# A change to a kernel

A Trainium2 kernel in raw Bass. Each change is traced through the code before it is run; then its result is given, and at the end why.

## The inputs

From the reference program:

~~~python
D_MODEL = 1024
BATCH = 1
SEQ = 512
DEPTH = 1
A_HEADS = 8
A_HEAD_DIM = 128
A_WIDTH = A_HEADS * A_HEAD_DIM
IDX_HEADS = 8
IDX_DIM = 64
TOPK_MAX = 256
Q_BLOCK = 64
B_HEADS = 8
B_KEY_DIM = 128
B_VAL_DIM = 128
B_QK_WIDTH = B_HEADS * B_KEY_DIM
B_V_WIDTH = B_HEADS * B_VAL_DIM
CONV_WIDTH = 4
CHUNK = 64
ROPE_THETA = 500000.0
ROPE_FRACTION = 4
EPS = 1e-6
SPLIT_SIZES = (A_WIDTH, A_WIDTH, A_WIDTH, A_WIDTH,
               IDX_HEADS * IDX_DIM, IDX_DIM, IDX_HEADS,
               B_QK_WIDTH, B_QK_WIDTH, B_V_WIDTH, B_V_WIDTH, B_HEADS, B_HEADS,
               D_MODEL, D_MODEL)
D_IN = 4 * A_WIDTH + IDX_HEADS * IDX_DIM + IDX_DIM + IDX_HEADS + 2 * B_QK_WIDTH + 2 * B_V_WIDTH + 2 * B_HEADS + 2 * D_MODEL
kernel_name = "hybrid_dsa_gdn_gated_merge_block"
_drawn_inputs = setup_inputs
def setup_inputs(seed: int = 0) -> dict:
    key = jax.random.key(seed)
    ks = jax.random.split(key, 20)
    nrm = jax.random.normal
    d = D_MODEL
    conv_ch = 2 * B_QK_WIDTH + B_V_WIDTH
    dt = jnp.exp(jax.random.uniform(ks[10], (DEPTH, B_HEADS), minval=np.log(1e-3), maxval=np.log(1e-1)))
    return {
        "x": nrm(ks[0], (BATCH, SEQ, d), jnp.float32),
        "c": nrm(ks[1], (BATCH, d), jnp.float32),
        "positions": (jnp.arange(SEQ, dtype=jnp.int32)[None, :]
                      + jax.random.randint(ks[2], (BATCH, 1), 0, 1024, dtype=jnp.int32)),
        "w_ada": nrm(ks[3], (DEPTH, d, 3 * d), jnp.float32) * (0.5 * d ** -0.5),
        "b_ada": nrm(ks[4], (DEPTH, 3 * d), jnp.float32) * 0.01,
        "pre_norm_gain": 1.0 + 0.05 * nrm(ks[5], (DEPTH, d), jnp.float32),
        "post_norm_gain": 1.0 + 0.05 * nrm(ks[6], (DEPTH, d), jnp.float32),
        "w_in": nrm(ks[7], (DEPTH, d, D_IN), jnp.float32) * d ** -0.5,
        "idx_k_ln_gain": 1.0 + 0.05 * nrm(ks[8], (DEPTH, IDX_DIM), jnp.float32),
        "idx_k_ln_bias": 0.02 * nrm(ks[9], (DEPTH, IDX_DIM), jnp.float32),
        "dn_conv_w": nrm(ks[11], (DEPTH, CONV_WIDTH, conv_ch), jnp.float32) * CONV_WIDTH ** -0.5,
        "dn_a_log": jnp.log(jax.random.uniform(ks[12], (DEPTH, B_HEADS), minval=1.0, maxval=16.0)),
        "dn_dt_bias": dt + jnp.log(-jnp.expm1(-dt)),
        "dn_norm_gain": 1.0 + 0.05 * nrm(ks[13], (DEPTH, B_VAL_DIM), jnp.float32),
        "w_a_out": nrm(ks[14], (DEPTH, A_WIDTH, d), jnp.float32) * A_WIDTH ** -0.5,
        "w_b_out": nrm(ks[15], (DEPTH, B_V_WIDTH, d), jnp.float32) * B_V_WIDTH ** -0.5,
        "w_o": nrm(ks[16], (DEPTH, d, d), jnp.float32) * d ** -0.5,
    }
def setup_inputs(seed=0):
    import zlib
    import numpy as np
    out = dict(_drawn_inputs(seed))
    spreads = {}
    factors = {'b_ada': 3.62, 'idx_k_ln_gain': 4.176, 'idx_k_ln_bias': 6.978, 'dn_norm_gain': 2.752}
    for name, (base, spread) in spreads.items():
        noise = np.random.default_rng([zlib.crc32(name.encode()), seed]).standard_normal(out[name].shape)
        drawn = base * np.exp(spread * noise) if base else spread * noise
        out[name] = __import__('jax').numpy.asarray(drawn.astype(out[name].dtype))
    for name, factor in factors.items():
        out[name] = (out[name] * factor).astype(out[name].dtype)
    return out
~~~

## The kernel

This version passes the check below. Parts that the changes do not touch are left out, as marked.

~~~python
from contextlib import ExitStack
import numpy as np
import concourse.bass as bass
from concourse import mybir
ALU = mybir.AluOpType
ACT = mybir.ActivationFunctionType
AX_X = mybir.AxisListType.X
F32 = mybir.dt.float32
F32R = mybir.dt.float32r
BF16 = mybir.dt.bfloat16
I32 = mybir.dt.int32
P = 128
D = 1024
S = 512
KT = D // P
NT = S // P
HEADS = 8
HD = 128
IDX_HEADS, IDX_DIM = 8, 64
TOPK = min(256, S // 4)
CONV = 4
# ... lines 22 to 41 left out
R_CONV, R_GAIN, R_BADA, R_C = 0, CONV * 24, CONV * 24 + 8, CONV * 24 + 24
# ... lines 43 to 47 left out
N_FIRST = 5
GROUPS = 5
# ... lines 50 to 63 left out
OUT_TURN = (Q_OUT - N_FIRST) % RING
OUT_SLOTS = ([slice(0, 2), slice(2, 4)], [slice(1, 3), slice(0, 4, 3)], [slice(2, 4), slice(0, 2)],
             [slice(0, 4, 3), slice(1, 3)])[OUT_TURN]
FIRST_BANK = (1 - (Q_OUT - 1 - N_FIRST)) % PROJ_BANKS
OUT_COLS = [P * (n ^ 1 if OUT_TURN % 2 == 1 and n // 2 % 2 == (OUT_TURN == 1) else n) for n in range(8)]
N_ROUNDS = 4 * (Q_OUT - N_FIRST)
def begins(kind, h):
    return 4 * (UNITS.index((kind, h)) - N_FIRST)
# ... lines 72 to 108 left out
    at = C_FREQ
# ... lines 110 to 118 left out
        self.sem, self.steps, self.made = sem, list(steps), 0
        assert len(set(self.steps)) == len(self.steps)
    def at(self, step, h=0):
        return self.sem, h * len(self.steps) + (self.steps.index(step) + 1)
    def inc(self, step):
        assert self.steps[self.made % len(self.steps)] == step, (step, self.steps[self.made % len(self.steps)])
        self.made += 1
        return self.sem, 1
# ... lines 127 to 129 left out
def program(nc, ctx, x, positions, first_cols, w_mod, w_gate, b_gate, post_gain, w_first, w_units, cst_in, cols_in, out):
# ... lines 131 to 144 left out
    pcol = place("pcol", [P, 2, P])
# ... lines 146 to 155 left out
    h_hi = place("h_hi", [P, KT, S], F32R)
    h_lo = place("h_lo", [P, KT, S], F32R)
# ... lines 158 to 163 left out
    L = place("L", [P, HEADS, NT, P])
# ... lines 165 to 229 left out
    x_res = place("x_res", [P, NT, D], at=where["h_hi"])
    out_sb = place("out_sb", [P, NT, D], at=where["h_lo"])
# ... lines 232 to 234 left out
    first_hi = place("first_hi", [P, KT, N_FIRST, P], F32R, at=where["L"])
    first_lo = place("first_lo", [P, KT, N_FIRST, P], F32R, at=where["L"] + KT * N_FIRST * P * 4)
    mod_rows = place("mod_rows", [P, GROUPS, KT, 2 * P], at=where["diag"])
    first_raw = place("first_raw", [P, FIRST_RAW, N_FIRST, P], at=where["diag"] + GROUPS * KT * 2 * P * 4)
# ... lines 239 to 251 left out
    ps = ctx.enter_context(nc.psum_tensor("ps", [P, 8, S], F32))
    def bank(b):
        return ps[:, b, :]
# ... lines 255 to 265 left out
    G, GC, GL, BETA, EGC, EKD, EGL, NBEGC, HBETA, TMP, NBETA, NGC = range(12)
# ... lines 267 to 274 left out
    L_BANK = [6, 7, 3, 4]
    GRAM_BANK = [5, 6, 7, 4, 5, 5, 5, 5]
# ... lines 277 to 280 left out
    def pcol_at(n, h):
        return pcol[:, 0, n + h:n + h + 1]
# ... lines 283 to 290 left out
    def steps(name, names):
        return Steps(sem(name), names)
    s_rows, s_ident, s_cst, s_cols, s_pos, s_bc, s_xres, s_out = (sem(n) for n in (
        "rows_loaded", "identity_loaded", "constants_loaded", "columns_loaded", "positions_loaded", "gate_rows_loaded",
        "residual_loaded", "output_stored"))
    s_x = [sem(f"x_loaded{i}") for i in range(NT)]
    s_mod = [[sem(f"w_ada_loaded{g}_{n}") for n in range(2)] for g in range(GROUPS)]
    s_first = [sem(f"first_weights_loaded{n}") for n in range(FIRST_RAW)]
    s_raw = [sem(f"weights_loaded{s}") for s in range(RING)]
    s_gct, s_zero = sem("decay_rows_stored"), sem("inverse_tiles_zeroed")
    s_low = [sem(f"key_decay_loaded{h}") for h in range(HEADS)]
    s_pb = sem("query_decay_loaded")
    s_turned, s_kodd = sem("index_rows_gathered"), sem("odd_key_rows_loaded")
    s_back = [sem(f"index_rows_returned{n}") for n in range(4)]
    s_lst = [sem(f"lower_stored{h}") for h in range(HEADS)]
    s_blk = [sem("lower_blocks_loaded0"), sem("lower_blocks_loaded1")]
    s_inv = [sem("inverse_stored0"), sem("inverse_stored1")]
    s_pair = [sem("pairs_loaded0"), sem("pairs_loaded1")]
    s_corner = [sem("corners_stored0"), sem("corners_stored1")]
# ... lines 310 to 322 stand in the diff
    small_act = steps("small_act", ["smT", "tanh", "ab", "na", "ln", "gcT", "egc", "egl", "ekd", "kE", "kO"])
    small_dve = steps("small_dve", ["sm", "mu", "mus", "cent", "csq", "var", "iw", "z", "az", "kd0", "kd1", "beta", "sp1", "sp", "g",
                                    "gc", "ngc", "dkd", "nbeta", "hbeta", "nbegc", "kx", "ksh", "kss", "kcc", "kE"])
    small_pool = steps("small_pool", ["ms", "rstd"])
    iq_act = steps("iq_act", ["q"])
    iq_dve = steps("iq_dve", ["sh", "ss", "ad"])
    iq_pool = steps("iq_pool", ["cc"])
    LOGITS = [(2 * n + b, qt) for n in range(IDX_HEADS // 2) for qt in (1, 2, 3) for b in range(2)]
    logit_pe = steps("logit_pe", [f"l{hd}_{qt}" for hd, qt in LOGITS])
    logit_act = steps("logit_act", [f"r{hd}_{qt}" for hd, qt in LOGITS])
    logit_dve = steps("logit_dve", [f"s{hd}_{qt}" for hd, qt in LOGITS]
                      + [f"{a}{qt}" for qt in (1, 2, 3) for a in ("tril", "fill")] + ["m0"])
    top_dve = steps("top_dve", [f"{a}{t}" for t in (0, 1, 2) for a in ("max", "take")])
    ga_act = steps("ga_act", ["t"])
    key_act = steps("key_act", ["tap", "tanh"])
# ... lines 338 to 354 left out
    solve_pe = steps("solve_pe", ["kT", "Z32", "dU32", "qk", "ssq", "Z64", "T32", "vT", "dU64"])
    solve_act = steps("solve_act", ["kd", "ssq", "T32", "vb"])
# ... lines 357 to 367 left out
    attend_act = steps("attend_act", ["Vt", "e0", "e1", "e2", "e3", "pc0", "pc1", "pc2", "pc3", "hi"])
# ... lines 369 to 377 left out
    norm_dve = steps("norm_dve", [f"{a}{t}" for a in "AB" for t in range(NT)]
                     + [f"{a}{t}" for t in range(NT) for a in ("C", "x0", "x1")])
# ... lines 380 to 388 left out
    def bank_of(q):
        if PROJ_BANKS <= q < N_FIRST:
            return q
        return ((q - N_FIRST if q >= N_FIRST else q) + FIRST_BANK) % PROJ_BANKS
    def before_in_bank(q):
        return q - PROJ_BANKS if q >= N_FIRST + PROJ_BANKS else q - N_FIRST
    def slot_of(q):
        return (q - N_FIRST) % RING
    def unit_bank(kind, h):
        return bank_of(UNITS.index((kind, h)))
# ... lines 399 to 402 left out
    def _(sp):
        sp.dma_start(pos_i[:], positions).then_inc(s_pos, 16)
        sp.dma_start(cols[:], cols_in).then_inc(s_cols, 16)
        for i in range(NT):
# ... lines 407 to 409 left out
            elif i == 1:
                sp.dma_start(pcol[:], first_cols).then_inc(s_rows, 16)
        def conditioning(k):
            if k >= GROUPS:
                sp.wait_ge(*pro_pe.at(f"mod{k - GROUPS}"))
            for n in range(2):
                half = slice(n * KT // 2, (n + 1) * KT // 2)
                sp.dma_start(mod_rows[:, k % GROUPS, half, :], w_mod[k, :, half, :]).then_inc(s_mod[k % GROUPS][n], 16)
# ... lines 418 to 424 left out
        def load(q):
            if q >= N_FIRST + RING:
                sp.wait_ge(lo_made, q - N_FIRST - RING + 1)
            sp.dma_start(raw[:, slot_of(q), :, :], w_units[q - N_FIRST]).then_inc(s_raw[slot_of(q)], 16)
# ... lines 429 to 456 left out
        def pair_part(ap, h, row, col, rows, n):
            return bass.AP(ap.tensor, ap.offset + h * NT * TILE + row * P + col, [[2 * STEP, 64], [P, rows], [1, n]])
# ... lines 459 to 513 left out
        for q in range(N_FIRST, N_FIRST + RING):
            load(q)
            if q == N_FIRST:
                sp.dma_start(cst[:, 1:, :], cst_in[:, 1:, :]).then_inc(s_cst, 16)
        for r in range(-5, N_ROUNDS + 8):
            if (r - 3) % 4 == 0 and N_FIRST + RING <= (r - 3) // 4 + N_FIRST + 6 < len(UNITS):
                load((r - 3) // 4 + N_FIRST + 6)
# ... lines 521 to 555 left out
            if r in (2, 10, 38, 42):
                clear(((2, 10, 38, 42).index(r),))
            for k in range(KT):
                if r == R_MIX[1] + 6 * k:
                    gate_weights(k)
            if r == R_MIX[1] + 6 * KT + 4:
                gate_rows()
            if r == R_MIX[7] + 6:
                unit_ready(sp, "GB", KT - 1)
                sp.dma_start(x_res[:], x.rearrange("(i p) d -> p i d", p=P)).then_inc(s_xres, 16)
        for t in range(NT):
            for n in range(2):
                sp.wait_ge(*norm_dve.at(f"x{n}{t}"))
                sp.dma_start(out[blk(t), n * S:(n + 1) * S], out_sb[:, t, n * S:(n + 1) * S]).then_inc(s_out, 16)
        sp.wait_ge(s_out, 16 * 2 * NT)
# ... lines 571 to 587 stand in the diff
                if k == 0:
                    pe.wait_ge(hi_made, q - N_FIRST + 1)
                    pe.wait_ge(lo_made, q - N_FIRST + 1)
                pe.matmul(out_ap, w_hi[:, slot, k, :], rhs_hi(k), start=(k == 0), stop=False)
                pe.matmul(out_ap, w_hi[:, slot, k, :], rhs_lo(k), start=False, stop=False)
                mm = pe.matmul(out_ap, w_lo[:, slot, k, :], rhs_hi(k), start=False, stop=(k == KT - 1))
                if k == KT - 1:
                    mm.then_inc(unit_done, 1)
        def h_rhs(k):
            return h_hi[:, k, :]
        def hl_rhs(k):
            return h_lo[:, k, :]
        def part(r):
            q, quarter = r // 4 + N_FIRST, r % 4
            kind = UNITS[q][0]
# ... lines 603 to 616 left out
        pe.wait_ge(s_ident, 16)
        pe.wait_ge(*pro_dve.at("rowsI"))
        for n in range(2):
            for i in range(NT):
                pe.transpose(ps[0:2 * N_AFREQ, 2 * n, blk(i)], rexp[:, n, i, 0:2 * N_AFREQ], ident)
                mm = pe.transpose(ps[:, 2 * n + 1, blk(i)], rexp[:, n, i, 2 * N_AFREQ:], ident)
        mm.then_inc(*pro_pe.inc("tables"))
        def turn(k):
            if k == 0:
                pe.wait_ge(*pro_dve.at(f"xn{NT - 1}"))
            if k >= 2:
                pe.wait_ge(*pro_act.at(f"h{k - 2}"))
            for i in range(NT):
                mm = pe.transpose(ps[:, 6 + k % 2, blk(i)], x_sb[:, i, blk(k)], ident)
            mm.then_inc(*pro_pe.inc(f"x{k}"))
# ... lines 632 to 637 stand in the diff
                               start=True, stop=True)
            mm.then_inc(*pro_pe.inc(f"mod{k}"))
# ... lines 640 to 652 stand in the diff
                for i in range(NT):
                    mm = pe.transpose(ps[:, 6, i * P:i * P + N_SMALL], smT[0:N_SMALL, blk(i)], ident[0:N_SMALL, 0:N_SMALL])
                mm.then_inc(*small_pe.inc("smT"))
            elif r == R_DECAY:
                pe.wait_ge(s_cst, 16)
                pe.wait_ge(*small_dve.at("g"))
                g_all = gsc[:, G, :, :].rearrange("p i h -> p (i h)")
                pe.matmul(ps[:, 6, 0:NT * HEADS], triu, g_all, start=True, stop=True).then_inc(*small_pe.inc("gc"))
                pe.matmul(ps[:, 6, NT * HEADS:2 * NT * HEADS], ones, g_all, start=True, stop=True).then_inc(
                    *small_pe.inc("gl"))
                for i in range(NT):
                    mm = pe.matmul(ps[0:HEADS, 7, blk(i)], gsc[:, G, i, :], triu, start=True, stop=True)
                mm.then_inc(*small_pe.inc("gcT"))
            elif r == R_IKEY - 2:
                pe.wait_ge(*small_dve.at("kd1"))
# ... lines 668 to 671 left out
        def logits(r):
            for m, (hd, qt) in enumerate(LOGITS):
# ... lines 674 to 681 left out
                if m % 2 == 0 and m >= 4:
                    pe.wait_ge(*logit_dve.at("s{}_{}".format(*LOGITS[m - 3])))
                n = (qt + 1) * P
                rows = slice(64 * (hd % 2), 64 * (hd % 2) + 64)
                pe.matmul(ps[:, L_BANK[m % 4], 0:n], iq[rows, hd // 2, blk(qt)], kpad[rows, hd % 2, 0:n], start=True,
                          stop=True).then_inc(*logit_pe.inc(f"l{hd}_{qt}"))
# ... lines 688 to 699 left out
        def solve(h, rel):
# ... lines 701 to 709 left out
            elif rel == 7:
# ... lines 711 to 715 left out
                for i in range(NT):
                    mm = pe.matmul(packed(bank(3))[:, i], L[:, h, i, :], odd_blocks(U[:, par])[:, i], start=True, stop=True)
                mm.then_inc(*solve_pe.inc("Z32"))
            elif rel == 9:
                pe.wait_ge(*solve_dve.at("Z32", h))
                pe.wait_ge(s_T, (h + 1) * 16)
                for i in range(NT):
                    mm = pe.matmul(packed(bank(3))[:, i], T[:, i, :], odd_blocks(Zs[:])[:, i], start=True, stop=True)
# ... lines 724 to 730 left out
            elif rel == 10:
# ... lines 732 to 737 left out
                mm.then_inc(*solve_pe.inc("ssq"))
# ... lines 739 to 747 left out
            elif rel == 12:
                pe.wait_ge(*v_dve.at("s", h))
                pe.wait_ge(*solve_act.at("ssq", h))
# ... lines 751 to 842 left out
        def gate_sum():
            pe.wait_ge(*gate_dve.at(f"g{KT - 1}"))
            pe.wait_ge(*attend_act.at("pc3", HEADS - 1))
            for n in range(2):
                mm = pe.matmul(bank(3 + n), ones, gate[:, n * S:(n + 1) * S], start=True, stop=True)
# ... lines 848 to 865 left out
        for g in range(4):
            pair = OUT_SLOTS[g % 2]
            pe.wait_ge(hi_made, Q_OUT - N_FIRST + 2 * g + 2)
            pe.wait_ge(lo_made, Q_OUT - N_FIRST + 2 * g + 2)
# ... lines 870 to 892 left out
    def _(act):
        def split(q):
            slot = slot_of(q)
            act.wait_ge(s_raw[slot], ((q - N_FIRST) // RING + 1) * 16)
            if q - RING >= Q_OUT + 2:
                act.wait_ge(*norm_pe.at(f"A{NT - 1}"))
            elif q >= N_FIRST + RING:
                act.wait_ge(unit_done, q - RING + 1)
            act.activation(w_hi[:, slot], raw[:, slot], ACT.Copy).then_inc(hi_made, 1)
        def first_split(k):
            act.wait_ge(s_first[k % FIRST_RAW], (k // FIRST_RAW + 1) * 16)
            act.activation(first_hi[:, k], first_raw[:, k % FIRST_RAW], ACT.Copy).then_inc(*pro_act.inc(f"wh{k}"))
        act.wait_ge(*pro_dve.at("clampc"))
        act.activation(rsc[:], rred[:], ACT.Sin).then_inc(*pro_act.inc("sin"))
        for i in range(NT):
            act.wait_ge(s_x[i], 16)
# ... lines 909 to 916 stand in the diff
            act.activation(tab_sin[0:rows, t, :], ps[0:rows, t, :], ACT.Copy,
                           scale=cols[0:rows, C_SIGN + t:C_SIGN + t + 1]).then_inc(*pro_act.inc(name))
        for t, (rows, name) in enumerate(((2 * N_AFREQ, "cosA"), (P, "cosI"))):
            act.activation(tab_cos[0:rows, t, :], ps[0:rows, 2 + t, :], ACT.Copy).then_inc(*pro_act.inc(name))
        for k in range(KT):
            act.wait_ge(*pro_pe.at(f"x{k}"))
            act.wait_ge(*pro_dve.at(f"scale{k}"))
            if k >= 2:
                act.wait_ge(*pro_pool.at(f"lo{k - 2}"))
            act.activation(h_f32[:, k % 2, :], ps[:, 6 + k % 2, :], ACT.Identity, bias=small_cols[:, 8 + k:9 + k],
# ... lines 927 to 932 stand in the diff
                split(N_FIRST + k - 6)
        def small(r):
            if r == 0:
                unit_ready(act, "S", 0)
                act.activation(smT[0:N_SMALL, :], ps[0:N_SMALL, bank_of(0), :], ACT.Copy).then_inc(*small_act.inc("smT"))
            elif r == 1:
                act.wait_ge(*small_dve.at("sm"))
                act.activation(gsc[:, TMP, :, :], sm[:, :, SM_BETA:SM_BETA + HEADS], ACT.Tanh, scale=0.5).then_inc(
                    *small_act.inc("tanh"))
                act.wait_ge(*small_dve.at("az"))
                act.activation(gsc[:, EGC, :, :], gsc[:, EKD, :, :], ACT.Exp, scale=-1.0).then_inc(*small_act.inc("ab"))
                act.wait_ge(s_rows, 16)
                act.activation(small_cols[:, 48:56], pcol[:, 1, R2_ALOG:R2_ALOG + HEADS], ACT.Exp).then_inc(*small_act.inc("na"))
            elif r == 3:
                act.wait_ge(*small_dve.at("sp1"))
                act.activation(gsc[:, EGC, :, :], gsc[:, EGC, :, :], ACT.Ln).then_inc(*small_act.inc("ln"))
            elif r == R_DECAY:
                act.wait_ge(*small_pe.at("gcT"))
                act.activation(gcT[:], ps[0:HEADS, 7, :], ACT.Copy).then_inc(*small_act.inc("gcT"))
# ... lines 952 to 955 left out
            elif r == R_IKEY:
                act.wait_ge(*small_dve.at("kx"))
                act.activation(kpad[0:64, 0, :], kx[0:64, :], ACT.Copy).then_inc(*small_act.inc("kE"))
                act.activation(kpad[64:P, 1, :], kx[64:P, :], ACT.Copy).then_inc(*small_act.inc("kO"))
        def index_rows(r):
            for n in range(4):
                if r == ends_at("I", n):
                    unit_ready(act, "I", n)
                    act.activation(iq[:, n, :], bank(unit_bank("I", n)), ACT.Copy).then_inc(*iq_act.inc("q"))
            for m, (hd, qt) in enumerate(LOGITS):
                if r != R_LOGIT[m]:
                    continue
                act.wait_ge(*logit_pe.at(f"l{hd}_{qt}"))
                n = (qt + 1) * P
                act.activation(ps[:, L_BANK[m % 4], 0:n], ps[:, L_BANK[m % 4], 0:n], ACT.Relu, scale=IDX_DIM ** -0.5).then_inc(
                    *logit_act.inc(f"r{hd}_{qt}"))
        def merge_gate(n):
            unit_ready(act, "GA", n)
            act.activation(th[:, n, :], bank(unit_bank("GA", n)), ACT.Tanh, scale=0.5).then_inc(*ga_act.inc("t"))
        def key(h, rel):
            if rel == 0:
                unit_ready(act, "K", h)
                act.activation(kraw[:, h, :], bank(unit_bank("K", h)), ACT.Copy, scale=pcol_at(R_CONV + 3 * 24 + 8, h)).then_inc(
                    *key_act.inc("tap"))
            elif rel == 2:
# ... lines 981 to 985 left out
                act.activation(tz[:, 1, :], kraw[:, h, :], ACT.Tanh, scale=0.5).then_inc(*key_act.inc("tanh"))
        def low_decay(h):
            act.wait_ge(s_low[h], 16)
            act.wait_ge(*small_dve.at("ngc"))
            for i in range(NT):
                ins = act.activation(L[:, h, i, :], L[:, h, i, :], ACT.Relu, bias=gcol(NGC, h, i))
            ins.then_inc(*low_act.inc("y"))
            act.wait_ge(*low_act.at("y", h))
            act.activation(L[:, h], L[:, h], ACT.Exp, scale=-1.0).then_inc(*low_act.inc("d"))
# ... lines 995 to 999 left out
        def rows(h, rel):
            if rel == 4:
# ... lines 1002 to 1007 left out
                act.activation(yq[:], bank(unit_bank("Q", h)), ACT.Copy, scale=pcol_at(R_CONV + 3 * 24, h)).then_inc(
                    *q_act.inc("tap"))
            elif rel == 6:
# ... lines 1011 to 1013 left out
                act.activation(tz[:, 0, :], yq[:], ACT.Tanh, scale=0.5).then_inc(*q_act.inc("tanh"))
            elif rel == 8:
# ... lines 1016 to 1018 left out
                act.activation(yv[:], bank(unit_bank("V", h)), ACT.Copy, scale=pcol_at(R_CONV + 3 * 24 + 16, h)).then_inc(
                    *v_act.inc("tap"))
            elif rel == 10:
                act.wait_ge(*v_dve.at("3", h))
                act.wait_ge(*q_dve.at("s", h))
                act.activation(tz[:, 0, :], yv[:], ACT.Tanh, scale=0.5).then_inc(*v_act.inc("tanh"))
            elif rel == 12:
# ... lines 1026 to 1029 left out
                act.activation(tz[:, 1, :], bank(unit_bank("Z", h)), ACT.Tanh, scale=0.5).then_inc(*z_act.inc("tanh"))
        def solve(h, rel):
            if rel == 0:
# ... lines 1033 to 1035 left out
                for i in range(NT):
                    ins = act.activation(kd[:, h % 2, i, :], ps[:, 5, blk(i)], ACT.Copy, scale=gcol(EKD, h, i))
                ins.then_inc(*solve_act.inc("kd"))
            elif rel == 10:
                act.wait_ge(*solve_pe.at("ssq", h))
                act.activation(kst[:, SSQ, h, :], ps[:, 5, 0:NT], ACT.Copy).then_inc(*solve_act.inc("ssq"))
            elif rel == 11:
                act.wait_ge(*solve_pe.at("T32", h))
                act.activation(T[:], tiles(bank(4)), ACT.Copy).then_inc(*solve_act.inc("T32"))
            elif rel == 13:
# ... lines 1046 to 1049 left out
                for i in range(NT):
                    ins = act.activation(vb[:, i, :], ps[:, 5, blk(i)], ACT.Copy, scale=kcol(VCOL, h, i))
                ins.then_inc(*solve_act.inc("vb"))
        def scan(h, rel):
            if rel in (17, 20, 23, 26):
                i = (rel - 17) // 3
                act.wait_ge(*scan_pe.at(f"O{i}", h))
                act.activation(o_tok[:, i, :], ps[:, 6, P:2 * P], ACT.Copy).then_inc(*scan_act.inc(f"o{i}"))
                if i == NT - 1:
# ... lines 1059 to 1061 left out
                    for t in range(NT):
                        ins = act.activation(junk[:, t, :], o_tok[:, t, :], ACT.Square, scale=HD ** -0.5,
                                             accum_out=fo[:, h, 0, t:t + 1])
                    ins.then_inc(*scan_act.inc("so"))
            elif rel == 28:
                act.wait_ge(*scan_pool.at("f", h))
                for t in range(NT):
                    ins = act.activation(o_tok[:, t, :], o_tok[:, t, :], ACT.Copy, scale=fo[:, h, 1, t:t + 1])
                ins.then_inc(*scan_act.inc("on"))
            elif rel == 30:
                act.wait_ge(*scan_dve.at("og", h))
                act.activation(ob_hi[:, h, :], obt[:], ACT.Copy).then_inc(*scan_act.inc("ohi"))
        def attention_rows(h, r):
            if r == ends_at("AQ", h):
# ... lines 1076 to 1083 left out
                act.activation(qk2[h % 2][:, 0, :], bank(unit_bank("AQ", h)), ACT.Copy).then_inc(*aq_act.inc("c"))
            if r == ends_at("AK", h):
                unit_ready(act, "AK", h)
                act.activation(qk2[h % 2][:, 1, :], bank(unit_bank("AK", h)), ACT.Copy).then_inc(*ak_act.inc("c"))
            if r == ends_at("AV", h):
# ... lines 1089 to 1093 left out
                act.activation(vT[:], bank(unit_bank("AV", h)), ACT.Copy).then_inc(*av_act.inc("c"))
            if r == ends_at("AZ", h):
# ... lines 1096 to 1100 left out
                act.activation(za[:], bank(unit_bank("AZ", h)), ACT.Tanh, scale=0.5).then_inc(*az_act.inc("c"))
        SB = (3, 4, 6, 7)
        def attend(h, rel):
            if rel == 0:
# ... lines 1105 to 1107 left out
                act.activation(Vt[:].rearrange("p i f -> p (i f)"), bank(5), ACT.Copy).then_inc(*attend_act.inc("Vt"))
            elif rel == 3:
                act.wait_ge(*attend_dve.at("nb", h))
                for qt in range(NT):
                    act.activation(prob[:, keys(qt)], prob[:, keys(qt)], ACT.Exp, bias=amx[:, 1, qt:qt + 1],
                                   scale=HD ** -0.5, accum_out=amx[:, 2, qt:qt + 1]).then_inc(*attend_act.inc(f"e{qt}"))
            elif rel in (6, 7):
                for kt in (0, 1) if rel == 6 else (2, 3):
# ... lines 1116 to 1118 left out
                    act.activation(probT[:, PO[kt]:PO[kt] + S - kt * P], ps[:, SB[kt], kt * P:S], ACT.Copy).then_inc(
                        *attend_act.inc(f"pc{kt}"))
            elif rel == 9:
# ... lines 1122 to 1124 left out
                act.activation(oa_hi[h][:], oat[:], ACT.Copy).then_inc(*attend_act.inc("hi"))
        def mix(m, r):
            if r == ends_at("GB", m):
# ... lines 1128 to 1132 left out
                act.activation(th_b[:], bank(unit_bank("GB", m)), ACT.Tanh, scale=0.5).then_inc(*mix_act.inc("tb"))
            if r == ends_at("AO", m):
# ... lines 1135 to 1137 left out
                act.activation(y_hi[m][:], ysum[0][:], ACT.Copy, scale=0.5).then_inc(*mix_act.inc("yhi"))
        def inverse(b, rel):
            if rel == -4:
# ... lines 1141 to 1143 left out
                act.activation(binv[:, 1], cols[:, C_EYE:C_EYE + SUB * SUB].rearrange("p (i j) -> p i j", i=SUB), ACT.Copy).then_inc(
                    *inv_act.inc("T"))
            elif rel == len(INV_ROWS[b]):
                act.wait_ge(*inv_dve.at(f"r{SUB - 1}", b))
                act.activation(binv[:, 2], binv[:, 1].rearrange("p i j -> p j i"), ACT.Copy).then_inc(*inv_act.inc("U"))
        def corners(b):
# ... lines 1150 to 1152 left out
            act.activation(pair_xt[:], pair_x[:].rearrange("p i c -> p c i"), ACT.Copy).then_inc(*inv_act.inc("X"))
        for r in range(N_ROUNDS):
# ... lines 1155 to 1179 left out
            if r % 4 == 1 and r // 4 + N_FIRST + 2 < len(UNITS):
                split(r // 4 + N_FIRST + 2)
# ... lines 1182 to 1184 left out
        for n, part in enumerate("ABC"):
            for t in range(NT):
                act.wait_ge(*norm_pe.at(f"{part}{t}"))
                at = oscr[:, t, :, :].rearrange("p a b -> p (a b)")[:, O_COLS[part]]
                act.activation(at, o_row(t)[:, O_COLS[part]], ACT.Square, scale=1.0 / 32.0,
                               accum_out=small_cols[:, 4 * n + t:4 * n + t + 1]).then_inc(*norm_act.inc(f"{part}{t}"))
    @block.gpsimd
    def _(pool):
        def split(q):
            slot = slot_of(q)
            pool.wait_ge(hi_made, q - N_FIRST + 1)
            if q - RING >= Q_OUT + 2:
                pool.wait_ge(*norm_pe.at(f"A{NT - 1}"))
            elif q >= N_FIRST + RING:
                pool.wait_ge(unit_done, q - RING + 1)
            for ks in (slice(0, KT // 2), slice(KT // 2, KT)):
                ins = pool.tensor_tensor(w_lo[:, slot, ks], raw[:, slot, ks], w_hi[:, slot, ks].bitcast(F32), ALU.subtract)
            ins.then_inc(lo_made, 1)
# ... lines 1203 to 1205 left out
        for i in range(NT):
            pool.wait_ge(*pro_act.at(f"ssq{i}"))
# ... lines 1208 to 1212 left out
        def first_split(k):
            pool.wait_ge(*pro_act.at(f"wh{k}"))
            pool.tensor_tensor(first_lo[:, k], first_raw[:, k % FIRST_RAW], first_hi[:, k].bitcast(F32), ALU.subtract).then_inc(
# ... lines 1216 to 1218 left out
        for k in range(KT):
            pool.wait_ge(*pro_act.at(f"hi{k}"))
            pool.tensor_tensor(h_lo[:, k, :], h_f32[:, k % 2, :], h_hi[:, k, :].bitcast(F32), ALU.subtract).then_inc(
# ... lines 1222 to 1224 left out
            if k >= 6:
                split(N_FIRST + k - 6)
        pool.wait_ge(*pro_pe.at(f"mod{KT - 1}"))
# ... lines 1228 to 1252 left out
        def query(h, rel):
            if rel == 8:
                pool.wait_ge(*q_dve.at("s", h))
                if h >= 1:
                    pool.wait_ge(*solve_pe.at("ssq", h - 1))
# ... lines 1258 to 1262 left out
            elif rel == 11:
                pool.wait_ge(*solve_act.at("ssq", h))
# ... lines 1265 to 1277 left out
        for r in range(N_ROUNDS):
# ... lines 1279 to 1291 left out
            if r % 4 == 1 and r // 4 + N_FIRST + 2 < len(UNITS):
                split(r // 4 + N_FIRST + 2)
        for q in range(Q_OUT + 2, Q_OUT + 8):
            split(q)
        for t in range(NT):
            acc = small_cols[:, 16 + t:17 + t]
            pool.wait_ge(*norm_act.at(f"B{t}"))
            pool.tensor_tensor(acc, small_cols[:, t:t + 1], small_cols[:, 4 + t:5 + t], ALU.add).then_inc(
                *norm_pool.inc(f"AB{t}"))
            pool.wait_ge(*norm_pool.at(f"AB{t}"))
            pool.tensor_scalar(acc, acc, EPS, None, ALU.add).then_inc(*norm_pool.inc(f"eps{t}"))
        for t in range(NT):
            acc = small_cols[:, 16 + t:17 + t]
            pool.wait_ge(*norm_act.at(f"C{t}"))
            pool.wait_ge(*norm_pool.at(f"eps{t}"))
            pool.tensor_tensor(acc, acc, small_cols[:, 8 + t:9 + t], ALU.add).then_inc(*norm_pool.inc(f"ms{t}"))
            pool.wait_ge(*norm_pool.at(f"ms{t}"))
            pool.tensor_tensor(acc, acc, nhalf[:, 0:1], ALU.pow).then_inc(*norm_pool.inc(f"rs{t}"))
    @block.vector
    def _(dve):
        dve.wait_ge(s_pos, 16)
        dve.tensor_copy(pos_f[:], pos_i[:]).then_inc(*pro_dve.inc("posf"))
        dve.wait_ge(*pro_dve.at("posf"))
        dve.wait_ge(s_cols, 16)
        r, rc = rred[:, 0], rred[:, 1]
        dve.tensor_tensor(rang[:], pos_f[:].unsqueeze(2).to_broadcast([P, NT, N_FREQ]),
                          cols[:, C_FREQ:C_FREQ + N_FREQ].unsqueeze(1).to_broadcast([P, NT, N_FREQ]), ALU.mult).then_inc(
            *pro_dve.inc("ang"))
        dve.wait_ge(*pro_dve.at("ang"))
        magic = 1.5 * 2.0 ** 23
        dve.tensor_scalar(rturn[:], rang[:], 1.0 / (2 * np.pi), magic, ALU.mult, ALU.add).then_inc(*pro_dve.inc("turns"))
        dve.wait_ge(*pro_dve.at("turns"))
        dve.tensor_scalar(rturn[:], rturn[:], magic, None, ALU.subtract).then_inc(*pro_dve.inc("whole"))
# ... lines 1325 to 1327 left out
        dve.wait_ge(*pro_dve.at("whole"))
        dve.scalar_tensor_tensor(out=r, in0=rturn[:], scalar=-c1, in1=rang[:], op0=ALU.mult, op1=ALU.add).then_inc(
            *pro_dve.inc("r1"))
        for n, cc in ((2, c2), (3, c3)):
            dve.wait_ge(*pro_dve.at(f"r{n - 1}"))
            dve.scalar_tensor_tensor(out=r, in0=rturn[:], scalar=-cc, in1=r, op0=ALU.mult, op1=ALU.add).then_inc(
                *pro_dve.inc(f"r{n}"))
        dve.wait_ge(*pro_dve.at("r3"))
        dve.tensor_scalar(rc, r, np.pi / 2, None, ALU.add).then_inc(*pro_dve.inc("rc"))
        dve.wait_ge(*pro_dve.at("rc"))
        dve.tensor_scalar(rturn[:], rc, np.pi, -2 * np.pi, ALU.is_gt, ALU.mult).then_inc(*pro_dve.inc("wrap"))
        dve.wait_ge(*pro_dve.at("wrap"))
        dve.tensor_tensor(rc, rc, rturn[:], ALU.add).then_inc(*pro_dve.inc("rc2"))
        pi = float(np.nextafter(np.float32(np.pi), np.float32(0)))
        dve.tensor_scalar(r, r, -pi, pi, ALU.max, ALU.min).then_inc(*pro_dve.inc("clamp"))
        dve.wait_ge(*pro_dve.at("rc2"))
        dve.tensor_scalar(rc, rc, -pi, pi, ALU.max, ALU.min).then_inc(*pro_dve.inc("clampc"))
        dve.wait_ge(s_rows, 16)
        dve.tensor_scalar(small_cols[:, 16:24], pcol[:, 0, R_BADA + 8:R_BADA + 16], 1.0, None, ALU.add).then_inc(
            *pro_dve.inc("bias1"))
        dve.tensor_scalar(small_cols[:, 44:45], pcol[:, 1, R2_NG:R2_NG + 1], 0.5, None, ALU.mult).then_inc(
            *pro_dve.inc("hgain"))
        dve.wait_ge(*pro_act.at("sin"))
        made, packed_sc = rexp[:].rearrange("p a i f -> p (a i) f"), rsc[:].rearrange("p a i f -> p (a i) f")
        for name, at, count, n in (("rowsA", 0, N_AFREQ, 2), ("rowsI", N_AFREQ, N_IFREQ, P // N_IFREQ)):
            dve.tensor_copy(made[:, :, 2 * at:2 * at + n * count].rearrange("p b (m f) -> p b m f", m=n),
                            packed_sc[:, :, at:at + count].unsqueeze(2).to_broadcast([P, 2 * NT, n, count])).then_inc(
                *pro_dve.inc(name))
        def scale_rows(i):
# ... lines 1357 to 1385 stand in the diff
            if r == 1:
                dve.wait_ge(*small_pe.at("smT"))
                dve.tensor_copy(sm[:], tiles(bank(6))[:, :, 0:N_SMALL]).then_inc(*small_dve.inc("sm"))
                dve.wait_ge(*small_dve.at("sm"))
                dve.tensor_reduce(small_cols[:, 32:36], sm[:, :, 0:IDX_DIM], AX_X, ALU.add).then_inc(*small_dve.inc("mu"))
                dve.wait_ge(*small_dve.at("mu"))
                dve.tensor_scalar(small_cols[:, 32:36], small_cols[:, 32:36], 1.0 / IDX_DIM, None, ALU.mult).then_inc(
                    *small_dve.inc("mus"))
                dve.wait_ge(*small_dve.at("mus"))
                dve.tensor_tensor(cent[:], sm[:, :, 0:IDX_DIM], per_tile(small_cols[:, 32:36], IDX_DIM),
                                  ALU.subtract).then_inc(*small_dve.inc("cent"))
                dve.wait_ge(*small_dve.at("cent"))
                dve.tensor_tensor(csq[:], cent[:], cent[:], ALU.mult).then_inc(*small_dve.inc("csq"))
                dve.wait_ge(*small_dve.at("csq"))
                dve.tensor_reduce(small_cols[:, 36:40], csq[:], AX_X, ALU.add).then_inc(*small_dve.inc("var"))
                dve.tensor_scalar(sm[:, :, SM_IW:SM_IW + IDX_HEADS], sm[:, :, SM_IW:SM_IW + IDX_HEADS], IDX_HEADS ** -0.5,
                                  None, ALU.mult).then_inc(*small_dve.inc("iw"))
                dve.tensor_tensor(gsc[:, G, :, :], sm[:, :, SM_DECAY:SM_DECAY + HEADS],
                                  pcol[:, 1, R2_DT:R2_DT + HEADS].unsqueeze(1).to_broadcast([P, NT, HEADS]), ALU.add).then_inc(
# ... lines 1405 to 1444 left out
            elif r == R_IKEY:
                dve.wait_ge(*small_pe.at("kT"))
                dve.tensor_scalar(kx[:], bank(3), pcol[:, 1, R2_LNG:R2_LNG + 1], pcol[:, 1, R2_LNB:R2_LNB + 1], ALU.mult,
# ... lines 1448 to 1456 left out
        def index_rows(r):
# ... lines 1458 to 1466 left out
            for m, (hd, qt) in enumerate(LOGITS):
# ... lines 1468 to 1471 left out
                dve.wait_ge(*logit_act.at(f"r{hd}_{qt}"))
                if hd == 0:
                    ins = dve.tensor_scalar(score[:, keys(qt)], ps[:, L_BANK[m % 4], 0:n], w, None, ALU.mult)
                else:
                    dve.wait_ge(*logit_dve.at(f"s{hd - 1}_{qt}"))
                    ins = dve.scalar_tensor_tensor(out=score[:, keys(qt)], in0=ps[:, L_BANK[m % 4], 0:n], scalar=w,
                                                   in1=score[:, keys(qt)], op0=ALU.mult, op1=ALU.add)
                ins.then_inc(*logit_dve.inc(f"s{hd}_{qt}"))
# ... lines 1480 to 1507 left out
        def key(h, rel):
            if h < 7 and rel == 0:
                taps(key_dve, key_act, kraw[:, h, :], bank(unit_bank("K", h)), 1, h)
            elif h == 7 and rel in (0, 1):
                taps(key_dve, key_act, kraw[:, h, :], bank(unit_bank("K", h)), 1, h, ((1,), (2, 3))[rel])
            elif rel == 3:
                swish(key_dve, key_act, kraw[:, h, :], tz[:, 1, :], h)
        def rows(h, rel):
            if rel in (4, 5):
                taps(q_dve, q_act, yq[:], bank(unit_bank("Q", h)), 0, h, ((1,), (2, 3))[rel - 4])
            elif rel == 7:
                swish(q_dve, q_act, yq[:], tz[:, 0, :], h)
            elif rel in (8, 9):
                taps(v_dve, v_act, yv[:], bank(unit_bank("V", h)), 2, h, ((1,), (2, 3))[rel - 8])
            elif rel == 11:
                swish(v_dve, v_act, yv[:], tz[:, 0, :], h)
            elif rel == 13:
                dve.wait_ge(*z_act.at("tanh", h))
                dve.scalar_tensor_tensor(out=zb[:, h % 2, :], in0=tz[:, 1, :], scalar=1.0, in1=bank(unit_bank("Z", h)),
                                         op0=ALU.add, op1=ALU.mult).then_inc(*z_dve.inc("s"))
        def gram(h):
# ... lines 1529 to 1538 left out
            for i in range(NT):
                ins = dve.scalar_tensor_tensor(out=L[:, h, i, :], in0=ps[:, GRAM_BANK[h], blk(i)], scalar=kcol(LCOL, h, i),
                                               in1=L[:, h, i, :], op0=ALU.mult, op1=ALU.mult)
            ins.then_inc(*gram_dve.inc("L"))
# ... lines 1543 to 1573 left out
        def solve(h, rel):
            par = h % 2
            if rel == 7:
                dve.wait_ge(*solve_pe.at("Z32", h))
                mask = odd_blocks(cst[:, C_M32:C_M32 + 1, :])
                dve.tensor_tensor(odd_blocks(Zs[:]), packed(bank(3)), mask.to_broadcast([P, NT, 2, 32]), ALU.mult).then_inc(
                    *solve_dve.inc("Z32"))
            elif rel == 9:
                dve.wait_ge(*solve_pe.at("dU32", h))
                dve.tensor_tensor(odd_blocks(U[:, par]), odd_blocks(U[:, par]), packed(bank(3)), ALU.add).then_inc(
# ... lines 1584 to 1586 left out
                dve.tensor_tensor(intra[:, par], tiles(bank(4)), Dup[:], ALU.mult).then_inc(*solve_dve.inc("A"))
            elif rel == 11:
                dve.wait_ge(*solve_pe.at("Z64", h))
                dve.tensor_copy(Zs[0:64, :, 64:P], tiles(bank(3))[0:64, :, 64:P]).then_inc(*solve_dve.inc("Z64"))
            elif rel == 13:
                dve.wait_ge(*solve_pe.at("dU64", h))
                dve.wait_ge(*solve_dve.at("U32", h))
                dve.tensor_tensor(U[0:64, par, :, 64:P], U[0:64, par, :, 64:P], tiles(bank(3))[0:64, :, 64:P],
                                  ALU.add).then_inc(*solve_dve.inc("U64"))
        def scan(h, rel):
# ... lines 1597 to 1600 left out
            elif rel in (17, 20, 23):
                i = (rel - 17) // 3
                dve.wait_ge(*scan_pe.at(f"S{i}", h))
                if i == 0:
                    ins = dve.tensor_copy(state[:, 0, :], ps[:, 7, 0:P])
                else:
                    dve.wait_ge(*scan_dve.at(f"st{i - 1}", h))
                    ins = dve.scalar_tensor_tensor(out=state[:, i % 2, :], in0=state[:, (i - 1) % 2, :],
                                                   scalar=gcol(EGL, h, i), in1=ps[:, 7, 0:P], op0=ALU.mult, op1=ALU.add)
                ins.then_inc(*scan_dve.inc(f"st{i}"))
# ... lines 1611 to 1615 left out
            elif rel == 29:
# ... lines 1617 to 1619 left out
                dve.scalar_tensor_tensor(out=obt[:], in0=bank(7), scalar=small_cols[:, 44:45], in1=zb[:, h % 2, :],
# ... lines 1621 to 1625 left out
        def attention_rows(h, r):
# ... lines 1627 to 1643 left out
            if r == ends_at("AZ", h):
                dve.wait_ge(*az_act.at("c", h))
                dve.scalar_tensor_tensor(out=za[:], in0=za[:], scalar=1.0, in1=bank(unit_bank("AZ", h)), op0=ALU.add,
                                         op1=ALU.mult).then_inc(*az_dve.inc("s"))
        SB = (3, 4, 6, 7)
        def attend(h, rel):
# ... lines 1650 to 1668 left out
            elif rel == 8:
                dve.wait_ge(*attend_pe.at("pv", h))
                dve.wait_ge(*az_dve.at("s", h))
                dve.scalar_tensor_tensor(out=oat[:], in0=bank(5), scalar=0.5, in1=za[:], op0=ALU.mult,
                                         op1=ALU.mult).then_inc(*attend_dve.inc("oa"))
            elif rel == 9:
                dve.wait_ge(*attend_act.at("hi", h))
                dve.tensor_tensor(oa_lo[h][:], oat[:], oa_hi[h][:].bitcast(F32), ALU.subtract).then_inc(
                    *attend_dve.inc("lo"))
        def mix(m, r):
            if r == ends_at("BO", m):
                unit_ready(dve, "BO", m)
                dve.wait_ge(*mix_act.at("tb", m))
                dve.scalar_tensor_tensor(out=ysum[1][:], in0=th_b[:], scalar=1.0, in1=bank(unit_bank("BO", m)), op0=ALU.add,
                                         op1=ALU.mult).then_inc(*mix_dve.inc("yb"))
            if r == ends_at("AO", m):
# ... lines 1685 to 1689 left out
                dve.scalar_tensor_tensor(out=ysum[0][:], in0=th[:, m, :], scalar=1.0, in1=bank(unit_bank("AO", m)), op0=ALU.add,
# ... lines 1691 to 1696 left out
        def gate_rows(r):
            for k in range(KT):
                if r == R_MIX[1] + 6 * k + 4:
                    dve.wait_ge(s_gada[k % 2], (k // 2 + 1) * 16)
                    w = pcol[:, 0, R_C + k:R_C + k + 1]
                    if k == 0:
                        ins = dve.tensor_scalar(gate[:], ada[0][:], w, None, ALU.mult)
                    else:
                        dve.wait_ge(*gate_dve.at(f"g{k - 1}"))
                        ins = dve.scalar_tensor_tensor(out=gate[:], in0=ada[k % 2][:], scalar=w, in1=gate[:], op0=ALU.mult,
                                                       op1=ALU.add)
                    ins.then_inc(*gate_dve.inc(f"g{k}"))
            if r == R_MIX[1] + 6 * KT + 10:
                dve.wait_ge(*gate_pe.at("gate"))
                dve.wait_ge(s_bc, 32)
                for n in range(2):
                    half = slice(n * S, (n + 1) * S)
                    dve.tensor_tensor(gate[:, half], bank(3 + n), ada[0][:, half], ALU.add).then_inc(
# ... lines 1715 to 1782 left out
def laid_out(a):
# ... lines 1784 to 1788 left out
    cols[:, 0, R_C:R_C + 8] = a["c"].reshape(KT, P).T
# ... lines 1790 to 1795 left out
    mod = w_ada[:, 0:2 * D].reshape(KT, P, 2, KT, P).transpose(3, 1, 0, 2, 4).reshape(KT, P, KT, 2 * P)
    units = [unit_weights(q, a["w_in"], a["w_a_out"], a["w_b_out"], a["w_o"]) for q in range(len(UNITS))]
    first = np.stack(units[:N_FIRST]).transpose(2, 1, 0, 3)
    return {"x": a["x"], "positions": a["positions"].reshape(NT, P).T, "first_cols": cols, "w_mod": mod,
            "w_gate": w_ada[:, 2 * D:3 * D], "b_gate": b_ada[2 * D:3 * D], "post_gain": a["post_norm_gain"], "w_first": first,
            "w_units": np.stack(units[N_FIRST:])}
# ... lines 1802 to 1819 left out
~~~

## The check

Each version is built for the chip and then run in the instruction-level simulator with its race detector on. The run must end, and the outputs must be finite and agree with the reference within bounds. A version can fail by a data race, a semaphore race, a deadlock, NaN or inf, wrong values, a read of memory that it has not written, or a refusal by the build. The simulator fills memory that was never written with NaN and refuses most reads of bytes that still belong to an earlier tile.

## Change 1, to the kernel above

~~~diff
--- before.py
+++ after.py
@@ -310,13 +310,14 @@
     s_T, s_U = sem("T_loaded"), [sem("U_loaded0"), sem("U_loaded1")]
     s_gada = [sem("gate_weights_loaded0"), sem("gate_weights_loaded1")]
     hi_made, lo_made, unit_done = sem("hi_made"), sem("lo_made"), sem("unit_done")
-    pro_pe = steps("pro_pe", ["tables", "x0", "x1", "mod0", "mod1"]
-                   + [f"{a}{k}" for k in range(2, KT) for a in ("x", "mod")])
-    pro_act = steps("pro_act", ["sin"] + [f"ssq{i}" for i in range(NT)] + ["wh0", "wh1", "sinA", "sinI", "cosA", "cosI"]
-                    + [a for k in range(KT) for a in [f"h{k}", f"hi{k}"] + ([f"wh{k + 2}"] if k + 2 < KT else [])])
+    pro_pe = steps("pro_pe", ["tables", "x0", "x1", "mod0"]
+                   + [a for k in range(KT) for a in ([f"mod{k + 1}"] if k + 1 < KT else []) + ([f"x{k + 2}"] if k + 2 < KT else [])])
+    pro_act = steps("pro_act", ["sin"] + [f"ssq{i}" for i in range(NT)] + ["wh0", "wh1", "row0", "sinA", "sinI", "cosA", "cosI"]
+                    + [a for k in range(KT) for a in [f"h{k}", f"hi{k}"] + ([f"row{k + 1}"] if k + 1 < KT else []) + ([f"wh{k + 2}"] if k + 2 < KT else [])])
     pro_dve = steps("pro_dve", ["posf", "ang", "turns", "whole", "r1", "r2", "r3", "rc", "wrap", "rc2", "clamp", "clampc", "bias1", "hgain", "rowsA", "rowsI"]
-                    + [f"xn{i}" for i in range(NT)]
-                    + [f"{a}{k}" for k in range(KT) for a in [f"row{j}_" for j in range(KT)] + ["shift", "scale"]])
+                    + ["xn0", "xn1", "xn2"] + [f"row{j}_0" for j in range(1, 4)] + ["xn3"] + [f"row{j}_0" for j in range(4, KT)]
+                    + [a for k in range(KT) for a in ([f"row{j}_{k + 1}" for j in (1, 2)] if k + 1 < KT else [])
+                       + [f"shift{k}", f"scale{k}"] + ([f"row{j}_{k + 1}" for j in range(3, KT)] if k + 1 < KT else [])])
     pro_pool = steps("pro_pool", ["half", "ones"] + [f"{a}{i}" for i in range(NT) for a in ("ms", "rstd")] + ["wl0", "wl1"]
                      + [a for k in range(KT) for a in [f"lo{k}"] + ([f"wl{k + 2}"] if k + 2 < KT else [])] + ["zero"])
     small_pe = steps("small_pe", ["smT", "gc", "gl", "gcT", "kT"])
@@ -571,17 +572,22 @@
     @block.tensor
     def _(pe):
         def first_units(k):
+            last = k == KT - 1
             pe.wait_ge(*pro_act.at(f"wh{k}"))
+            pe.wait_ge(*pro_act.at(f"hi{k}"))
+            for q in range(N_FIRST):
+                pe.matmul(bank(bank_of(q)), first_hi[:, k, q, :], h_hi[:, k, :], start=(k == 0), stop=False)
+            if not last:
+                modulation(k + 1)
             pe.wait_ge(*pro_pool.at(f"wl{k}"))
-            pe.wait_ge(*pro_act.at(f"hi{k}"))
             pe.wait_ge(*pro_pool.at(f"lo{k}"))
             for q in range(N_FIRST):
-                out_ap = bank(bank_of(q))
-                pe.matmul(out_ap, first_hi[:, k, q, :], h_hi[:, k, :], start=(k == 0), stop=False)
-                pe.matmul(out_ap, first_hi[:, k, q, :], h_lo[:, k, :], start=False, stop=False)
-                mm = pe.matmul(out_ap, first_lo[:, k, q, :], h_hi[:, k, :], start=False, stop=(k == KT - 1))
-                if k == KT - 1:
+                pe.matmul(bank(bank_of(q)), first_lo[:, k, q, :], h_hi[:, k, :], start=False, stop=False)
+                mm = pe.matmul(bank(bank_of(q)), first_hi[:, k, q, :], h_lo[:, k, :], start=False, stop=last)
+                if last:
                     mm.then_inc(unit_done, 1)
+                if q == 1 and k + 2 < KT:
+                    turn(k + 2)
         def project(q, rhs_hi, rhs_lo, ks):
             slot, out_ap = slot_of(q), bank(bank_of(q))
             for k in ks:
@@ -632,6 +638,8 @@
         def modulation(k):
             if k == 0:
                 pe.wait_ge(*pro_pool.at("ones"))
+            else:
+                pe.wait_ge(*pro_dve.at(f"scale{k - 1}"))
             pe.wait_ge(*pro_dve.at(f"row{KT - 1}_{k}"))
             for n in range(2):
                 mm = pe.matmul(ps[:, 5, 2 * k + n:2 * k + n + 1], mod_rows[:, k % GROUPS, 0, n * P:(n + 1) * P], ones_p[:, 0:1],
@@ -640,13 +648,9 @@
         turn(0)
         turn(1)
         modulation(0)
-        modulation(1)
         pe.wait_ge(*pro_act.at("cosI"))
         for k in range(KT):
             first_units(k)
-            if k + 2 < KT:
-                turn(k + 2)
-                modulation(k + 2)
         def small(r):
             if r == 0:
                 pe.wait_ge(*small_act.at("smT"))
@@ -909,8 +913,14 @@
             if i > 0:
                 act.wait_ge(*pro_act.at(f"ssq{i - 1}"))
             act.activation(x_sq[:], x_sb[:, i, :], ACT.Square, accum_out=small_cols[:, i:i + 1]).then_inc(*pro_act.inc(f"ssq{i}"))
+        def first_row(k):
+            act.wait_ge(s_mod[k % GROUPS][0], (k // GROUPS + 1) * 16)
+            act.activation(mod_rows[:, k % GROUPS, 0, :], mod_rows[:, k % GROUPS, 0, :], ACT.Copy,
+                           scale=pcol[:, 0, R_C:R_C + 1]).then_inc(*pro_act.inc(f"row{k}"))
         first_split(0)
         first_split(1)
+        act.wait_ge(s_rows, 16)
+        first_row(0)
         act.wait_ge(*pro_pe.at("tables"))
         act.wait_ge(s_cols, 16)
         for t, (rows, name) in enumerate(((2 * N_AFREQ, "sinA"), (P, "sinI"))):
@@ -927,6 +937,8 @@
                            scale=small_cols[:, 24 + k:25 + k]).then_inc(*pro_act.inc(f"h{k}"))
             act.wait_ge(*pro_act.at(f"h{k}"))
             act.activation(h_hi[:, k, :], h_f32[:, k % 2, :], ACT.Copy).then_inc(*pro_act.inc(f"hi{k}"))
+            if k + 1 < KT:
+                first_row(k + 1)
             if k + 2 < KT:
                 first_split(k + 2)
             if k >= 6:
@@ -1357,29 +1369,35 @@
             dve.wait_ge(*pro_pool.at(f"rstd{i}"))
             dve.tensor_scalar(x_sb[:, i, :], x_sb[:, i, :], small_cols[:, 4 + i:5 + i], None, ALU.mult).then_inc(
                 *pro_dve.inc(f"xn{i}"))
-        def modulation(k):
+        def mod_sum(k, js):
             acc = mod_rows[:, k % GROUPS, 0, :]
-            for j in range(KT):
-                c_col = pcol[:, 0, R_C + j:R_C + j + 1]
-                if j % (KT // 2) == 0:
-                    dve.wait_ge(s_mod[k % GROUPS][2 * j // KT], (k // GROUPS + 1) * 16)
-                if j == 0:
-                    ins = dve.tensor_scalar(acc, acc, c_col, None, ALU.mult)
+            for j in js:
+                if j == KT // 2:
+                    dve.wait_ge(s_mod[k % GROUPS][1], (k // GROUPS + 1) * 16)
+                if j == 1:
+                    dve.wait_ge(*pro_act.at(f"row{k}"))
                 else:
                     dve.wait_ge(*pro_dve.at(f"row{j - 1}_{k}"))
-                    ins = dve.scalar_tensor_tensor(out=acc, in0=mod_rows[:, k % GROUPS, j, :], scalar=c_col, in1=acc, op0=ALU.mult,
-                                                   op1=ALU.add)
-                ins.then_inc(*pro_dve.inc(f"row{j}_{k}"))
+                dve.scalar_tensor_tensor(out=acc, in0=mod_rows[:, k % GROUPS, j, :], scalar=pcol[:, 0, R_C + j:R_C + j + 1], in1=acc,
+                                         op0=ALU.mult, op1=ALU.add).then_inc(*pro_dve.inc(f"row{j}_{k}"))
+        def mod_columns(k):
             dve.wait_ge(*pro_pe.at(f"mod{k}"))
             dve.tensor_tensor(small_cols[:, 8 + k:9 + k], ps[:, 5, 2 * k:2 * k + 1], pcol[:, 0, R_BADA + k:R_BADA + k + 1],
                               ALU.add).then_inc(*pro_dve.inc(f"shift{k}"))
             dve.scalar_tensor_tensor(out=small_cols[:, 24 + k:25 + k], in0=ps[:, 5, 2 * k + 1:2 * k + 2],
                                      scalar=small_cols[:, 16 + k:17 + k], in1=pcol[:, 0, R_GAIN + k:R_GAIN + k + 1], op0=ALU.add,
                                      op1=ALU.mult).then_inc(*pro_dve.inc(f"scale{k}"))
-        for i in range(NT):
+        for i in range(3):
             scale_rows(i)
+        mod_sum(0, range(1, 4))
+        scale_rows(3)
+        mod_sum(0, range(4, KT))
         for k in range(KT):
-            modulation(k)
+            if k + 1 < KT:
+                mod_sum(k + 1, (1, 2))
+            mod_columns(k)
+            if k + 1 < KT:
+                mod_sum(k + 1, range(3, KT))
         swap_all = [i // 16 * 16 + (i + 8) % 16 for i in range(32)]
         swap_idx = [(i + 8) % 16 if i < 16 else i for i in range(32)]
         def small(r):
~~~

### Trace

1. Hunks in order.
   - Step lists: `pro_pe`, `pro_act` and `pro_dve` get new orders. `row0_k` leaves `pro_dve`, and `row{k}` enters `pro_act`.
   - `first_units`: matmuls regrouped over banks `bank_of(0..4)`, with `modulation(k + 1)` and `turn(k + 2)` moved inside.
   - `modulation`: adds a wait on `scale{k-1}`; bank 5 columns 2k and 2k+1.
   - PE prologue: `modulation(1)` and the trailing turn/modulation calls are removed.
   - ACT: new `first_row(k)`, in place on `mod_rows[:, k % GROUPS, 0, :]`, waiting `s_mod[k % GROUPS][0]`; `s_rows` wait added.
   - ACT loop: `first_row(k + 1)` after `hi{k}`.
   - DVE: `modulation` is split into `mod_sum` and `mod_columns`; `scale_rows(3)` is interleaved.

2. PE list against PE code. The list is tables, x0, x1, mod0, then for k=0 mod1, x2; k=1 mod2, x3; k=5 mod6, x7; k=6 mod7; k=7 nothing. The code issues turn(0), turn(1), modulation(0), then `modulation(k + 1)` guarded by `if not last`, then `turn(k + 2)` at `q == 1` guarded by `k + 2 < KT`. These agree on every trip, so the builder assertion in `inc` holds.

3. DVE list against DVE code. posf to rowsI are 16 steps. Then xn0, xn1, xn2 = 17..19; row1_0..row3_0 = 20..22; xn3 = 23; row4_0..row7_0 = 24..27. For k=0: row1_1 = 28, row2_1 = 29, shift0 = 30, scale0 = 31, row3_1..row7_1 = 32..36. Code: `for i in range(3)`, `mod_sum(0, range(1, 4))`, `scale_rows(3)`, `mod_sum(0, range(4, KT))`, then the loop. The orders agree; at k=7 only shift7 and scale7 remain.

4. ACT list against ACT code. sin = 1, ssq0..3 = 2..5, wh0 = 6, wh1 = 7, row0 = 8, sinA, sinI, cosA, cosI = 9..12, h0 = 13, hi0 = 14, row1 = 15, wh2 = 16. The code issues first_split(0), first_split(1), first_row(0), four tables, then h0, hi0, first_row(1), first_split(2). The orders agree.

5. Operands of `first_row`. It is an ACT Copy from F32 SBUF to F32 SBUF with a `[P, 1]` scale from `pcol`, legal for ScalarE. `pcol` is loaded under `s_rows`, which ACT now waits at 16. The row data has its own wait, `act.wait_ge(s_mod[k % GROUPS][0], (k // GROUPS + 1) * 16)`, needing 16 for k=0 and 32 for k=5.

6. Does DVE still have an order against the DMA of half 0, now that its wait on `s_mod[..][0]` is gone? For j=1 it waits `pro_act.at(f"row{k}")`, and ACT made that only after the DMA count. For j=4 it waits `s_mod[k % GROUPS][1]`. Both halves are covered. Reloading slot 0 for k=5 is held by `sp.wait_ge(*pro_pe.at(f"mod{k - GROUPS}"))`, and mod0 follows row7_0, hence row0 too. No race there.

7. Bank 5. PE writes columns 2 and 3 in modulation(1) while DVE may read columns 0 and 1 of the same bank, which the Trainium skill's PSUM page calls a collision. The new `pe.wait_ge(*pro_dve.at(f"scale{k - 1}"))` requires scale0 first. That closes the conflict.

8. Accumulation. For each of the five banks the first matmul at k=0 has `start=True`; all later ones have False. The transposes inside `turn` write banks 6 and 7, and modulation writes bank 5. The `bank_of` map gives q=3 and q=4 banks 3 and 4 if `PROJ_BANKS` is 3; its value is in lines left out. The regrouping only reorders terms of one sum.

9. The DVE loop at k=0 now. Does it reach scale0?
   - First call: `mod_sum(k + 1, (1, 2))`, that is `mod_sum(1, (1, 2))`.
   - Its j=1 branch is `dve.wait_ge(*pro_act.at(f"row{k}"))` with k=1, so `pro_act >= 15`.
   - Only after this come `mod_columns(0)` and the increment for scale0, which takes `pro_dve` to 31.
   - At the wait DVE has issued through row7_0, so `pro_dve` stands at 27.

10. The ACT loop at k=0. What must happen before row1?
    - It waits `act.wait_ge(*pro_pe.at(f"x{k}"))`, met after turn(0).
    - It waits `act.wait_ge(*pro_dve.at(f"scale{k}"))` with k=0, so `pro_dve >= 31`.
    - Then come h0, hi0, and only then `first_row(k + 1)`, which makes row1.
    - On arrival `pro_act` stands at 12 (cosI), so it cannot reach 15 before scale0.

11. Can anyone else advance either count? `pro_act` is incremented through `pro_act.inc`, and the list places row1 after h0 and hi0, matching the only call of `first_row(1)`. `pro_dve` reaches 31 only after row1_1, row2_1 and shift0, all behind the DVE wait. Each engine processes its own stream in order, and neither wait sits on a side path. So DVE holds scale0 until ACT makes row1, and ACT holds row1 until DVE makes scale0: a cycle.

12. Would a different reading of k break it? `first_row(0)` is issued ahead of the loop, so `mod_sum(0, ...)` gets row0 at 8 and runs. But row1 has no such early issue. The cycle is of the same form for every k from 0 to 6, and the first trip already closes it.

13. The other engines. PE finishes modulation(0) with mod0, then passes cosI (12) and wh0. It stops in `first_units(0)` at `pro_act.at("hi0")`, 14. Pool's h_lo loop stops at `pro_act.at("hi0")` as well. SP can pass conditioning(5) on mod0, but DMA completions raise only the `s_mod` and similar semaphores, none of which is `pro_act` or `pro_dve`.

14. Anything met before the stop? Until that point the accesses include those of steps 5 and 6 for group 0; PE has not reached step 7's modulation(1). PE reads `mod_rows` slot 0 after `row7_0`, and turn(0) waits xn3 (23), which stands after xn0..xn2 in the list. For the sum of group 0, the handover from `scale_rows(3)` to row4_0 is also held by the wait on row3_0. None of these races.

15. Forecast: the run stops with DVE waiting for `pro_act` 15 at a count of 12 and ACT waiting for `pro_dve` 31 at a count of 27, on every schedule, before any output is written. No other fault of equal certainty was found.

Verdict before the run: it deadlocks (chance of passing: 2 in 100).

### Result

The version deadlocked.

~~~text
DeadlockException: Deadlock detected!
simulate(): machine quiescent with 36 timeline(s) still parked — deadlock:
  core 0 I-211: parked on SemWait { wait: SyncWait { sync_type: semaphore, id: 173, ant_name: Some("pro_pool"), wait_mode: sem_ge_imm, wait_value: Some(14), wait_reg: None }, receive_overhead_ns: 0 }
  core 0 I-5066: parked on SemWait { wait: SyncWait { sync_type: semaphore, id: 172, ant_name: Some("pro_dve"), wait_mode: sem_ge_imm, wait_value: Some(31), wait_reg: None }, receive_overhead_ns: 8 }
  core 0 I-6430: parked on SemWait { wait: SyncWait { sync_type: semaphore, id: 171, ant_name: Some("pro_act"), wait_mode: sem_ge_imm, wait_value: Some(14), wait_reg: None }, receive_overhead_ns: 35 }
[cut]
~~~

## Trying a fix

Steps 9 to 11 found it: `pro_dve` 31 is ACT's wait for scale0, `pro_act` 14 is a wait for hi0, and `pro_pool` 14 is wl2, behind lo0. DVE's wait for 15 is cut. Issuing each next row before h{k} breaks the cycle and keeps DVE's new order.

~~~diff
--- before.py
+++ after.py
@@ -314,5 +314,5 @@
                    + [a for k in range(KT) for a in ([f"mod{k + 1}"] if k + 1 < KT else []) + ([f"x{k + 2}"] if k + 2 < KT else [])])
     pro_act = steps("pro_act", ["sin"] + [f"ssq{i}" for i in range(NT)] + ["wh0", "wh1", "row0", "sinA", "sinI", "cosA", "cosI"]
-                    + [a for k in range(KT) for a in [f"h{k}", f"hi{k}"] + ([f"row{k + 1}"] if k + 1 < KT else []) + ([f"wh{k + 2}"] if k + 2 < KT else [])])
+                    + [a for k in range(KT) for a in ([f"row{k + 1}"] if k + 1 < KT else []) + [f"h{k}", f"hi{k}"] + ([f"wh{k + 2}"] if k + 2 < KT else [])])
     pro_dve = steps("pro_dve", ["posf", "ang", "turns", "whole", "r1", "r2", "r3", "rc", "wrap", "rc2", "clamp", "clampc", "bias1", "hgain", "rowsA", "rowsI"]
                     + ["xn0", "xn1", "xn2"] + [f"row{j}_0" for j in range(1, 4)] + ["xn3"] + [f"row{j}_0" for j in range(4, KT)]
@@ -930,4 +930,6 @@
             act.activation(tab_cos[0:rows, t, :], ps[0:rows, 2 + t, :], ACT.Copy).then_inc(*pro_act.inc(name))
         for k in range(KT):
+            if k + 1 < KT:
+                first_row(k + 1)
             act.wait_ge(*pro_pe.at(f"x{k}"))
             act.wait_ge(*pro_dve.at(f"scale{k}"))
@@ -938,6 +940,4 @@
             act.wait_ge(*pro_act.at(f"h{k}"))
             act.activation(h_hi[:, k, :], h_f32[:, k % 2, :], ACT.Copy).then_inc(*pro_act.inc(f"hi{k}"))
-            if k + 1 < KT:
-                first_row(k + 1)
             if k + 2 < KT:
                 first_split(k + 2)
~~~

row{k+1} now needs only its DMA half, so DVE passes to scale{k} and ACT then makes h{k}. The list and the calls move together: row1 becomes 13, h0 14, hi0 15. Reloads from group 5 on wait for mod{k-5}, which PE makes trips earlier. The risk left is the order of SP's left-out loads, or a race in the regrouped prologue that the deadlock hid; both look small. Chance of passing: 87 in 100.

The patched version passed the check.

The pass bears out the cycle and shows no second fault behind it. The patch cures it and keeps DVE's order. The forecast's "needs only its DMA half" is too strong: from the second trip on, row{k+1} also stands behind hi{k-1} in ACT's stream. Given up is h{k} going ahead of row{k+1} and its load. Calling `mod_columns(k)` first on DVE, with its list, would also break the cycle. The patched version was not run on a chip.

## Why change 1 failed

The rule comes from the code: in-order streams must not wait on one another in a circle. Before the change DVE made `row0_k` itself, straight from the DMA count, so no sum of a group held a wait of its own on ACT, and ACT's wait for scale{k} could not close a circle through it.

A chip would be harmed too: the hang page of the Trainium skill names an unsatisfiable set of semaphore waits as a cause of hangs. Not run on a chip.

The trace in hindsight. The forecast of the trace was right, and steps 9 to 11 decided it. Step 14 is false where it says "the handover from `scale_rows(3)` to row4_0 is also held by the wait on row3_0": row3_0 is step 22 and xn3 is step 23, so that wait does not cover xn3. No harm follows, since the two write different buffers. Step 8 rested on the unprinted value of `PROJ_BANKS`, and step 13's "SP can pass conditioning(5)" leans on left-out issue order. The patched version passed with the regrouped matmuls and the new bank 5 wait in place, which agrees with steps 7 and 8 but tests neither hunk alone.

To carry over. When one engine takes over a step of another's chain, check on every trip that the producer does not issue that step behind its own wait on something that the consumer makes only after it, directly or through a third engine. Starting the chain one trip ahead is one way to close such a circle.
